# A change to a kernel

A Trainium2 kernel in Tile. Each change is traced through the code before it is run; then its result is given, and at the end why.

## The inputs

From the reference program:

~~~python
D_MODEL = 1024
BATCH = 1
SEQ = 512
DEPTH = 1
HEAD_DIM = 64
N_Q_HEADS = 8
N_KV_HEADS = 2
Q_GROUP = N_Q_HEADS // N_KV_HEADS
ATTN_WIDTH = N_Q_HEADS * HEAD_DIM
KV_WIDTH = N_KV_HEADS * HEAD_DIM
WINDOW = 128
ATTN_BLOCK = 128
ROPE_DIM = HEAD_DIM // 4
ROPE_THETA = 500000.0
N_G_HEADS = 8
G_HEAD_DIM = 64
GMLP_WIDTH = N_G_HEADS * G_HEAD_DIM
CHUNK = 128
MIX_WIDTH = ATTN_WIDTH + GMLP_WIDTH
IN_WIDTH = ATTN_WIDTH + 2 * KV_WIDTH + 2 * GMLP_WIDTH
SPLITS = (ATTN_WIDTH, ATTN_WIDTH + KV_WIDTH, ATTN_WIDTH + 2 * KV_WIDTH,
          ATTN_WIDTH + 2 * KV_WIDTH + GMLP_WIDTH)
N_EXPERTS = 32
TOP_K = 4
D_EXPERT = D_MODEL
SWIGLU_LIMIT = 7.0
SWIGLU_ALPHA = 1.702
EXPERT_BLOCK = 256
LN_EPS = 1e-5
DEEPNORM_ALPHA = (2.0 * DEPTH) ** 0.25
DEEPNORM_BETA = (8.0 * DEPTH) ** -0.25
kernel_name = "hybrid_swa_sink_gmlp_moe_deepnorm"
_first_inputs = setup_inputs
_narrow_inputs = setup_inputs
~~~

The reference program's inputs, by name, type and shape:

~~~text
x: float32 [1, 512, 1024]
positions: int32 [1, 512]
ln_in_g: float32 [1024]
ln_in_b: float32 [1024]
w_in: float32 [1, 1024, 1792]
b_in: float32 [1, 1792]
sinks: float32 [1, 8]
gn_g: float32 [1, 64]
gn_b: float32 [1, 64]
w_s: float32 [1, 8, 128, 128]
b_s: float32 [1, 8, 128]
w_out: float32 [1, 1024, 1024]
b_out: float32 [1, 1024]
ln1_g: float32 [1, 1024]
ln1_b: float32 [1, 1024]
w_router: float32 [1, 1024, 32]
b_router: float32 [1, 32]
w_gate_up: float32 [1, 32, 1024, 2048]
b_gate_up: float32 [1, 32, 2048]
w_down: float32 [1, 32, 1024, 1024]
b_down: float32 [1, 32, 1024]
ln2_g: float32 [1, 1024]
ln2_b: float32 [1, 1024]
~~~

## The kernel

This version passes the check below. Parts that the changes do not touch are left out, as marked.

~~~python
import math
from contextlib import ExitStack, contextmanager
import numpy as np
import concourse.bass as bass
import concourse.tile as tile
from concourse import mybir
from concourse._compat import with_exitstack
from concourse.masks import make_identity
F32 = mybir.dt.float32
F32R = mybir.dt.float32r
BF = mybir.dt.bfloat16
I32 = mybir.dt.int32
U32 = mybir.dt.uint32
U8 = mybir.dt.uint8
AF = mybir.ActivationFunctionType
OP = mybir.AluOpType
AX = mybir.AxisListType
PSUM = bass.MemoryType.PSUM
P = 128
D = 1024
S = 512
T = S // P
KT = D // P
HD = 64
NQ = 8
NKV = 2
E = 32
TOPK = 4
EPS = 1e-5
ALPHA = 2.0 ** 0.25
MAGIC = 12582912.0
NEG = -1e30
NRING_A = 3
NRING_B = 4
NSPLIT = 6
FM = 23
NPOOL = 6
LOOK = 4
INV_FREQ = [float(v) for v in np.float32(500000.0) ** (-np.arange(0, 16, 2, dtype=np.float32) / np.float32(16))]
def _bits(v, n):
    m, e = math.frexp(v)
    return math.ldexp(round(math.ldexp(m, n)), e - n)
# ... lines 43 to 52 left out
PIF = 3.1415925
PLAN = "L SS SS X SS SS X SS SS " + "L " * 13 + "SS SS"
@with_exitstack
def kernel_body(ctx: ExitStack, tc: tile.TileContext, x, pos, gb_in, w_in, b_in, sinks,
# ... lines 57 to 59 left out
    def rows(ap, n):
        return bass.AP(tensor=ap.tensor, offset=ap.offset, ap=[[0, P], [1, n]])
    const = ctx.enter_context(tc.tile_pool(name="const", bufs=1))
    ring = ctx.enter_context(tc.tile_pool(name="ring", bufs=NRING_A, reuse_waits="tile"))
    split = ctx.enter_context(tc.tile_pool(name="split", bufs=NSPLIT))
    dram = ctx.enter_context(tc.tile_pool(name="dram", bufs=1, space=bass.MemoryType.DRAM))
    h1d = dram.tile([S, D], F32, name="h1d")
    keep = ctx.enter_context(tc.tile_pool(name="keep", bufs=1))
    late = ExitStack()
    psp = ExitStack()
    ps = [psp.enter_context(tc.tile_pool(name="psp", bufs=1, space=PSUM))]
    def ps_pair(tag):
        return ps[0].tile([P, 2, 512], F32, name=tag)
    def ps_one():
        return ps[0].tile([P, 512], F32, name="accA", bufs=T)
    def ps_acc():
        return ps[0].tile([P, 2, 512], F32, name="acc", bufs=3)
    def ps_m():
        return ps[0].tile([P, 512], F32, name="misc", bufs=2)
    rings = [(ring, NRING_A)]
    turn = [0]
    def ring_tile(shape):
        if len(rings) == 1:
            return ring.tile(shape, F32, name="raw")
        i = turn[0]
        turn[0] = (i + 1) % (NRING_A + NRING_B)
        return rings[0 if i < NRING_A else 1][0].tile(shape, F32, name="raw")
    def load_w(src):
        raw = ring_tile([P, 4, 512])
        nc.sync.dma_start(out=raw, in_=src)
        return raw
    @contextmanager
    def in_order():
        traced = nc.cur_bb.bb.instructions
        n = len(traced)
        yield
        last = {}
        for i in traced[n:]:
            if i.engine in last:
                tc.add_manual_dep(i, last[i.engine].name, mybir.DependencyInfo(
                    mybir.DependencyClass.NoSync, mybir.DependencyReason.DATA), reason="in_order")
            last[i.engine] = i
    lo_turn = [0, 1 << 30, 3]
    def split_half(src, eng=None):
        hi = split.tile([P, 2, 512], F32R, name="hi")
        lo = split.tile([P, 2, 512], F32R, name="lo")
        nc.scalar.copy(out=hi, in_=src)
        lo_turn[0] += 1
        late_ = lo_turn[0] - lo_turn[1]
        eng = eng or nc.gpsimd if eng or 0 <= lo_turn[0] - FM < NPOOL or (lo_turn[0] % 5 in (1, 3) if late_ < 0 else late_ == lo_turn[2]) else nc.vector
        eng.tensor_sub(lo, src, hi)
        return hi, lo
    class Stream:
        def __init__(self):
            self.raw, self.parts, self.taken, self.done = [], {}, 0, 0
        def add(self, raw):
            self.raw.append(raw)
        def take(self, look=LOOK, eng=None):
            q = self.taken
            self.taken += 1
            while self.done <= q + look and self.done < 2 * len(self.raw):
                raw = self.raw[self.done // 2]
                self.parts[self.done] = split_half(raw[:, 2 * (self.done % 2):2 * (self.done % 2) + 2], eng)
                self.done += 1
            return self.parts.pop(q)
    stream = Stream()
    def neg_rsqrt(pool, dst, src, shape, scale, tag):
        w = pool.tile([P, 3] + shape, F32, name=tag, bufs=2)
        a, y, z = w[:, 0], w[:, 1], w[:, 2]
        vec = nc.vector
        vec.tensor_scalar(a, src, scale, EPS, op0=OP.mult, op1=OP.add)
# ... lines 131 to 140 left out
    def finish(pool, mv, n):
        rb = pool.tile([P, 2, n], F32, name="rb%d" % n, bufs=2)
        neg_rsqrt(pool, rb[:, 0], mv[:, :, 1], [n], 1.0, "nr%d" % n)
        nc.vector.tensor_mul(rb[:, 1], mv[:, :, 0], rb[:, 0])
        nc.vector.tensor_scalar(rb[:, 0], rb[:, 0], -1.0, None, op0=OP.mult)
        return rb[:, 0], rb[:, 1]
    ident = const.tile([P, P], F32)
    make_identity(nc, ident)
    hn = keep.tile([P, T, D], F32, name="hn")
    with ExitStack() as pc:
        def rpool(stack, name, bufs):
            return stack.enter_context(tc.tile_pool(name=name, bufs=bufs, side="right", reuse_waits="tile"))
# ... lines 153 to 160 left out
        gbt = pst.tile([16, P], F32, name="gbt")
        post = pst.tile([P, T], I32, name="post")
# ... lines 163 to 170 left out
        ones = pst.tile([P, P], F32, name="ones")
        nc.gpsimd.memset(ones, 1.0)
        mlow = pin.tile([P, P], F32, name="mlow")
        nc.gpsimd.affine_select(out=mlow, in_=ones, pattern=[[1, P]], compare_op=OP.is_ge, fill=0.0,
                                base=0, channel_multiplier=-1)
        mup = pin.tile([P, P], F32, name="mup")
        nc.gpsimd.affine_select(out=mup, in_=ones, pattern=[[-1, P]], compare_op=OP.is_gt, fill=0.0,
                                base=0, channel_multiplier=1)
        msel = pin.tile([P, P], U8, name="msel")
        tril = pin.tile([P, P], F32, name="tril")
# ... lines 181 to 183 left out
        inv = pst.tile([P, 8], F32, name="inv")
        for i in range(8):
            nc.gpsimd.memset(inv[:, i:i + 1], INV_FREQ[i])
        raw_kv = ring.tile([P, 4, 512], F32, name="raw")
# ... lines 188 to 190 left out
        bin_t = pin.tile([P, 768], F32, name="bin")
        nc.sync.dma_start(out=bin_t, in_=rows(b_in, 768))
        bg_raw = pst.tile([33, D], F32, name="bgr")
# ... lines 194 to 197 left out
        sink_t = pin.tile([P, NQ], F32, name="sink")
        bst = pin.tile([P, NQ], F32, name="bst")
        gng = pin.tile([P, HD], F32, name="gng")
        gnb = pin.tile([P, HD], F32, name="gnb")
        wst = pin.tile([P, NQ, P], F32, name="wst")
        for dst, src in ((sink_t, rows(sinks, NQ)), (bst, b_sT), (gng, rows(gn_g, HD)), (gnb, rows(gn_b, HD)), (wst, w_sT)):
# ... lines 204 to 206 left out
        bo = pin.tile([P, D], F32, name="bo")
# ... lines 208 to 215 left out
        for raw in raws:
# ... lines 217 to 219 left out
        gb = pst.tile([P, 2, KT], F32, name="gb")
        nc.vector.tensor_copy(gb.rearrange("p a k -> p (a k)"), gbp[:, 0:16])
        tT = pw.tile([P, 2, KT, S], F32R, name="tT")
        def split_T(src_p, k):
            nc.scalar.copy(out=tT[:, 0, k], in_=src_p)
            nc.vector.tensor_sub(tT[:, 1, k], src_p, tT[:, 0, k])
        def three(o, t, k, hi, lo, first, last):
            a = tT[:, 0, k, t * P:(t + 1) * P]
            b = tT[:, 1, k, t * P:(t + 1) * P]
            nc.tensor.matmul(o, lhsT=a, rhs=hi, start=first, stop=False)
            nc.tensor.matmul(o, lhsT=a, rhs=lo, start=False, stop=False)
            nc.tensor.matmul(o, lhsT=b, rhs=hi, start=False, stop=last)
        st = {}
        def bn(t, j):
            if t not in st:
                st[t] = wk.tile([P, 2, 6], F32, name="st%d" % t, bufs=1)
            nc.vector.bn_stats(st[t][:, j], hn[:, t, j * 512:(j + 1) * 512])
        def norm_in(ts):
            mv = wk.tile([P, len(ts), 2], F32, name="mv%d" % len(ts))
            for j, t in enumerate(ts):
                nc.vector.bn_aggr(mv[:, j], st[t])
            r, b = finish(wk, mv, len(ts))
            for j, t in enumerate(ts):
                nc.vector.tensor_scalar(hn[:, t], hn[:, t], r[:, j:j + 1], b[:, j:j + 1], op0=OP.mult, op1=OP.add)
        def turn_in(ts, q, eng):
# ... lines 245 to 248 left out
            hf = pst.tile([P, kn, n * P], F32, name="hf%d" % n, bufs=2)
# ... lines 250 to 266 left out
        def query(t, q):
            hi, lo = wq[q]
            for j in range(2):
                k = 2 * q + j
                three(accq[t], t, k, hi[:, j], lo[:, j], k == 0, k == KT - 1)
        def keyval(t, q):
            hi, lo = (w.rearrange("p a b -> p (a b)").rearrange("p (k n) -> p k n", n=256) for w in wkv[q])
            for j in range(4):
                k = 4 * q + j
                three(akv[:, t], t, k, hi[:, j], lo[:, j], k == 0, k == KT - 1)
        def rotary():
            posf = pst.tile([P, T], F32, name="posf")
            nc.gpsimd.tensor_copy(posf, post)
            ang = pst.tile([P, T, 8], F32, name="ang")
# ... lines 281 to 283 left out
            NA = T * 8
            trm = pst.tile([P, 3, NA], F32, name="trm")
            mq = pst.tile([P, 4, NA], F32, name="mq")
            v = nc.gpsimd
            pr = pst.tile([P, 3, NA], F32, name="pr")
            def mul_add(a, n, c):
                p = pr if len(a.shape) == 3 else pr[:, 0]
                v.tensor_scalar(p, n, c, None, op0=OP.mult)
                v.tensor_add(a, a, p)
            def rnd(dst, src, scale):
                v.tensor_scalar(dst, src, scale, MAGIC, op0=OP.mult, op1=OP.add)
                v.tensor_scalar(dst, dst, -MAGIC, None, op0=OP.add)
# ... lines 296 to 302 left out
            nred = pst.tile([P, 3, NA], F32, name="nred")
            def reduce(a, n):
                rnd(n, a, 1.0 / PI2)
                for cc in (C1, C2, C3):
                    mul_add(a, n, -cc)
# ... lines 308 to 318 left out
        with in_order():
# ... lines 320 to 330 left out
            query(0, 0)
            wq.append(stream.take(0, nc.gpsimd))
            wq.append(stream.take(0, nc.gpsimd))
            query(0, 1)
            lo = turn_in([1], 0, "v")
# ... lines 336 to 342 left out
            query(1, 0)
            wkv.append(stream.take(0, nc.vector))
            wkv.append(stream.take(0, nc.vector))
            angles = rotary()
            bn(3, 0)
# ... lines 348 to 355 left out
            sc = pin.tile([P, 2, T, 8], F32, name="sc")
# ... lines 357 to 362 left out
            bg = pin.tile([33, D], F32R, name="bg")
            nc.scalar.copy(out=bg, in_=bg_raw)
            nc.vector.tensor_sub(bg[32:33], bg_raw[32:33], bg[32:33])
            oner = pin.tile([33, P], F32R, name="oner")
            nc.scalar.copy(out=oner, in_=ones[0:33])
        p0.close()
        pa = pi.enter_context(ExitStack())
        att = rpool(pa, "att", 1)
        qk = pin.tile([P, T, 640], F32, name="qk")
        vt = pin.tile([P, T, 128], F32, name="vt")
        gu = pin.tile([P, T, 512], F32, name="gu")
        gv = pin.tile([P, T, 512], F32, name="gv")
        gvh = gv.rearrange("p t (h d) -> p t h d", d=HD)
        kT = att.tile([P, NKV, 2, S], F32R, name="kT")
        def rope(t0, c0, nh):
            ap = qk[:, t0:t0 + 2, c0:c0 + nh * HD].rearrange("p t (h d) -> p t h d", d=HD)
            sh = [P, 2, nh, 8]
            sb, cb = (sc[:, j, t0:t0 + 2, None, :].to_broadcast(sh) for j in range(2))
            r = pin.tile([P, 4] + sh[1:], F32, name="rp%d" % nh)
            a, b = ap[:, :, :, 0:8], ap[:, :, :, 8:16]
            nc.vector.tensor_mul(r[:, 0], a, cb)
            nc.vector.tensor_mul(r[:, 1], b, sb)
            nc.vector.tensor_mul(r[:, 2], b, cb)
            nc.vector.tensor_mul(r[:, 3], a, sb)
            nc.vector.tensor_sub(a, r[:, 0], r[:, 1])
            nc.vector.tensor_add(b, r[:, 2], r[:, 3])
        def bias_q(t):
            nc.vector.tensor_add(qk[:, t, 0:512], accq[t], bin_t[:, 0:512])
        def bias_kv(t):
            nc.vector.tensor_add(qk[:, t, 512:640], akv[:, t, 0:128], bin_t[:, 512:640])
            nc.vector.tensor_add(vt[:, t], akv[:, t, 128:256], bin_t[:, 640:768])
        def gating():
            for c, dst in ((512, gv), (0, gu)):
                acc = [ps_one() for _ in range(T)]
                for q in range(4):
                    hi, lo = stream.take()
                    for j in range(2):
                        k = q * 2 + j
                        for t in range(T):
                            if k == 0:
                                nc.tensor.matmul(acc[t], lhsT=oner, rhs=bg[:, c:c + 512], start=True, stop=False)
                            three(acc[t], t, k, hi[:, j], lo[:, j], False, k == KT - 1)
                            if k == KT - 1:
                                nc.scalar.activation(dst[:, t], acc[t], AF.Gelu)
                            yield
        fill = gating()
        def run(n):
            for _ in range(n):
                next(fill, None)
        H, hT_ = {}, {}
        def heads(n):
            kh = att.tile([P, NKV, 2, 2, HD], F32R, name="kh")
            kv = qk[:, n, 512:640].rearrange("p (g d) -> p g d", d=HD)
            for j in range(2):
                nc.scalar.copy(out=kh[:, :, 0, j], in_=kv)
                nc.vector.tensor_sub(kh[:, :, 1, j], kv, kh[:, :, 0, j])
            qh = att.tile([P, NQ, 2, HD], F32R, name="qh")
            qv = qk[:, n, 0:512].rearrange("p (h d) -> p h d", d=HD)
            nc.scalar.activation(qh[:, :, 0], qv, AF.Copy, scale=0.125)
            nc.vector.scalar_tensor_tensor(qh[:, :, 1], qv, 0.125, qh[:, :, 0], op0=OP.mult, op1=OP.subtract)
            H[n] = kh, qh
        def turn_k(n):
            khf = H[n][0].bitcast(F32)
            pt = ps_m()
            for g in range(NKV):
                for a in range(2):
                    i = g * 2 + a
                    nc.tensor.transpose(pt[:, i * P:(i + 1) * P], khf[:, g, a].rearrange("p a d -> p (a d)"), ident)
            nc.scalar.copy(out=kT[:, :, :, n * P:(n + 1) * P], in_=pt.rearrange("p (g a q) -> p g a q", g=2, a=2))
        def turn_q(n, g):
            qhf = H[n][1].bitcast(F32)
            pt = ps_m()
            for j in range(4):
                nc.tensor.transpose(pt[:, j * P:(j + 1) * P], qhf[:, g * 4 + j].rearrange("p a d -> p (a d)"), ident)
            qT = att.tile([P, 4, P], F32R, name="qT", bufs=2)
            nc.scalar.copy(out=qT, in_=pt.rearrange("p (h q) -> p h q", h=4))
            hT_[n, g] = qT
        A = {}
        def scores(n, g):
            sp = ps_pair("accD").rearrange("p a b -> p (a b)").rearrange("p (h j) -> p h j", j=256)
            k0, c0 = ((n - 1) * P, 0) if n else (0, P)
            for j in range(4):
                for a in range(2):
                    nc.tensor.matmul(sp[:, j, c0:256], lhsT=hT_[n, g][:, j], rhs=kT[:, g, a, k0:(n + 1) * P],
                                     start=a == 0, stop=a == 1)
            sb = att.tile([P, 4, P], F32, name="sb", bufs=2)
            if n:
                nc.scalar.copy(out=sb, in_=sp[:, :, 0:P])
            else:
                nc.gpsimd.memset(sb, NEG)
            A[n, g] = sp, sb
        def largest(n, g):
            sp, sb = A[n, g]
            nc.vector.copy_predicated(sb, msel[:, None, :].to_broadcast([P, 4, P]), sp[:, :, P:256])
            sm = att.tile([P, 5, 4], F32, name="sm", bufs=2)
            sk = sink_t[:, g * 4:g * 4 + 4]
            nc.vector.reduce_max(sm[:, 0], sb, axis=AX.X)
            nc.vector.tensor_tensor(sm[:, 0], sm[:, 0], sk, op=OP.max)
            nc.vector.tensor_scalar(sm[:, 1], sm[:, 0], -1.0, None, op0=OP.mult)
            nc.vector.tensor_add(sm[:, 2], sk, sm[:, 1])
            A[n, g] = sb, sm
        def exps(n, g):
            sb, sm = A[n, g]
            nc.scalar.activation(sm[:, 2], sm[:, 2], AF.Exp)
            for j in range(4):
                nc.scalar.activation(sb[:, j], sb[:, j], AF.Exp, bias=sm[:, 1, j:j + 1], scale=1.0,
                                     accum_out=sm[:, 3, j:j + 1])
        def turn_p(n, g):
            sb, sm = A[n, g]
            pt = ps_m()
            for j in range(4):
                nc.tensor.transpose(pt[:, j * P:(j + 1) * P], sb[:, j], ident)
            ptv = pt.rearrange("p (h q) -> p h q", h=4)
            pcur = att.tile([P, 4, P], F32, name="pcur", bufs=2)
            nc.vector.tensor_mul(pcur, ptv, mlow[:, None, :].to_broadcast([P, 4, P]))
            pprv = None
            if n:
                pprv = att.tile([P, 4, P], F32, name="pprv", bufs=2)
                nc.vector.tensor_mul(pprv, ptv, mup[:, None, :].to_broadcast([P, 4, P]))
            nc.vector.tensor_add(sm[:, 3], sm[:, 3], sm[:, 2])
            nc.vector.reciprocal(sm[:, 4], sm[:, 3])
            A[n, g] = pcur, pprv, sm
        def values(n, g):
            pcur, pprv, sm = A[n, g]
            po = ps_m()
            for j in range(4):
                if n:
                    nc.tensor.matmul(po[:, j * HD:(j + 1) * HD], lhsT=pprv[:, j],
                                     rhs=vt[:, n - 1, g * HD:(g + 1) * HD], start=True, stop=False)
                nc.tensor.matmul(po[:, j * HD:(j + 1) * HD], lhsT=pcur[:, j],
                                 rhs=vt[:, n, g * HD:(g + 1) * HD], start=not n, stop=True)
            A[n, g] = po, sm
        def weighted(n, g):
            po, sm = A.pop((n, g))
            nc.vector.tensor_tensor(qk[:, n, g * 256:(g + 1) * 256].rearrange("p (h d) -> p h d", d=HD),
                                    po[:, 0:256].rearrange("p (h d) -> p h d", d=HD),
                                    sm[:, 4, :, None].to_broadcast([P, 4, HD]), op=OP.mult)
        def gate_norm(t):
            gt = gvh[:, t:t + 2]
            gm = pin.tile([P, 2, 2, NQ], F32, name="gm")
            sq = pin.tile([P, 2, NQ, HD], F32, name="sq")
            nc.vector.reduce_sum(gm[:, 0], gt, axis=AX.X)
            nc.vector.tensor_scalar(gm[:, 0], gm[:, 0], 1.0 / HD, None, op0=OP.mult)
            nc.vector.tensor_tensor(gt, gt, gm[:, 0, :, :, None].to_broadcast([P, 2, NQ, HD]), op=OP.subtract)
            nc.scalar.activation(sq, gt, AF.Square)
            yield
            nc.vector.reduce_sum(gm[:, 1], sq, axis=AX.X)
            neg_rsqrt(pin, gm[:, 0], gm[:, 1], [2, NQ], 1.0 / HD, "nr8")
            nc.vector.scalar_tensor_tensor(gt, gt, -1.0, gm[:, 0, :, :, None].to_broadcast([P, 2, NQ, HD]),
                                           op0=OP.mult, op1=OP.mult)
            for j in range(2):
                nc.gpsimd.tensor_mul(gt[:, j], gt[:, j], gng[:, None, :].to_broadcast([P, NQ, HD]))
                nc.gpsimd.tensor_add(gt[:, j], gt[:, j], gnb[:, None, :].to_broadcast([P, NQ, HD]))
            yield
        def residual_in():
            nc.vector.tensor_scalar(gbb, gbb, ALPHA, None, op0=OP.mult)
            nc.gpsimd.tensor_add(gbb[:, 1], gbb[:, 1], bo)
            yield
            for t in range(T):
                nc.gpsimd.tensor_mul(hn[:, t], hn[:, t], gbb[:, 0])
                nc.gpsimd.tensor_add(hn[:, t], hn[:, t], gbb[:, 1])
                yield
        res = residual_in()
        gn = [gate_norm(0), gate_norm(2)]
        def slot(i):
            a, b = ((divmod(j, 2)) if 0 <= j < 2 * T else None for j in (i, i - 1))
            if b:
                turn_p(*b)
            if a:
                scores(*a)
            run(3)
            if a:
                largest(*a)
            if b:
                values(*b)
            if a:
                exps(*a)
            if b:
                weighted(*b)
            n = i // 2 + 1
            if n < T:
                if i % 2:
                    turn_k(n)
                    turn_q(n, 0)
                else:
                    heads(n)
            if a and not i % 2:
                turn_q(a[0], 1)
            run(5)
        with in_order():
            for t in (0, 1):
                bias_q(t)
# ... lines 555 to 571 left out
            for t in (2, 3):
                bias_kv(t)
            rope(2, 512, NKV)
            run(4)
            tri = nc.gpsimd.affine_select(out=wst, in_=wst, pattern=[[0, NQ], [1, P]], compare_op=OP.is_ge,
                                          fill=0.0, base=0, channel_multiplier=-1)
            for i in range(2 * T + 1):
                slot(i)
                if i >= 2:
                    next(res, None)
                if i >= 5:
                    next(gn[(i - 5) // 2], None)
            run(64)
            for g in range(2):
                pm = ps_pair("accD").rearrange("p a b -> p (a b)")
                for h in range(4 * g, 4 * g + 4):
                    pmv = pm[:, h % 4 * 256:h % 4 * 256 + 256].rearrange("p (t d) -> p t d", d=HD)
                    nc.tensor.matmul(pmv, lhsT=wst[:, h], rhs=gvh[:, :, h], start=True, stop=True)
                    gs = gu[:, :, h * HD:(h + 1) * HD]
                    nc.vector.scalar_tensor_tensor(gs, pmv, bst[:, h:h + 1], gs, op0=OP.add, op1=OP.mult)
            for _ in res:
                pass
        pa.close()
        for k in range(KT):
            pt = ps_m()
            for t in range(T):
                src = qk[:, t, k * P:(k + 1) * P] if k < 4 else gu[:, t, (k - 4) * P:(k - 3) * P]
                nc.tensor.transpose(pt[:, t * P:(t + 1) * P], src, ident)
            split_T(pt, k)
        pi.close()
        rt = ctx.enter_context(tc.tile_pool(name="rt", bufs=1, reuse_waits="tile"))
        ring_b = late.enter_context(tc.tile_pool(name="ringb", bufs=NRING_B, reuse_waits="tile"))
        rings.append((ring_b, NRING_B))
        wk2 = rpool(pc, "wk2", 2)
        l1 = [wk2.tile([P, D], F32, name="bc") for _ in range(2)]
# ... lines 607 to 609 left out
        wr = wk2.tile([P, KT, E], F32, name="wr", bufs=1)
        nc.sync.dma_start(out=wr, in_=w_router.rearrange("o (k p) e -> p (o k) e", p=P))
        brt = wk2.tile([P, E], F32, name="brt", bufs=1)
        nc.sync.dma_start(out=brt, in_=rows(b_router, E))
        wrh = wk2.tile([P, KT, 2, E], F32R, name="wrh", bufs=1)
        nc.scalar.copy(out=wrh[:, :, 0], in_=wr)
        nc.gpsimd.tensor_sub(wrh[:, :, 1], wr, wrh[:, :, 0])
        E2 = 2 * E
        def iota(tile_ap, n, base=0, cm=0):
            nc.gpsimd.iota(tile_ap, pattern=[[1, n]], base=base, channel_multiplier=cm,
                           allow_small_or_imprecise_dtypes=True)
        prow = rt.tile([P, 1], F32, name="prow")
        iota(prow, 1, cm=1)
        ie = rt.tile([P, E], F32, name="ie")
        iota(ie, E)
        slot1 = rt.tile([P, 2 * P], F32, name="slot1")
        nc.gpsimd.memset(slot1[:, 192:256], -1.0)
        iota(slot1[:, 0:192], 192, base=1)
        itok = rt.tile([P, S], F32, name="itok")
        iota(itok, S)
        oneb = rt.tile([P, P], BF, name="oneb")
        nc.gpsimd.memset(oneb, 1.0)
        before = rt.tile([P, P], BF, name="before")
        nc.gpsimd.affine_select(out=before, in_=oneb, pattern=[[1, P]], compare_op=OP.is_gt, fill=0.0,
                                base=0, channel_multiplier=-1)
        mhalf = rt.tile([P, 2, P], F32, name="mhalf")
        nc.gpsimd.memset(mhalf, 1.0)
        nc.gpsimd.memset(mhalf[:, 1, 64:P], 0.0)
        base = rt.tile([P, E], F32, name="base")
        nc.vector.tensor_scalar(base, ie, -1.0, float(E - 1), op0=OP.mult, op1=OP.add)
        nc.vector.memset(base[:, 0:1], 1.0e6)
        tmpc = rt.tile([P, 4], F32, name="tmpc")
# ... lines 642 to 648 left out
        zro = rt.tile([P, E], F32, name="zro")
        nc.gpsimd.memset(zro, 0.0)
        aux = rt.tile([P, T, E, 4], F32R, name="aux")
        aux0 = rt.tile([P, T, 4], F32R, name="aux0")
# ... lines 653 to 657 left out
        bt = rt.tile([P, D], F32R, name="bt")
        braw = wk2.tile([P, D], F32, name="braw", bufs=1)
        for j in range(4):
            nc.sync.dma_start(out=braw[j * E:(j + 1) * E], in_=b_gu[0, :, j // 2 * D:j // 2 * D + D])
        acc = [ps_one() for _ in range(T)]
        def first_half(t, k, hi, lo):
            three(acc[t], t, k, hi[:, k % 2], lo[:, k % 2], k == 0, k == KT - 1)
        for q in range(2):
            hi, lo = stream.take()
            for k in (2 * q, 2 * q + 1):
                for t in range(T):
                    first_half(t, k, hi, lo)
        sp2 = [stream.take(5 - q) for q in range(6)]
        G = keep.tile([P, T, E], F32, name="G")
        M2 = rt.tile([P, T, 4, E], BF, name="M2")
        for t in range(T):
            for k in range(4, KT):
                first_half(t, k, *sp2[(k - 4) // 2])
            o = ps_one() if t else ps_pair("accD")[:, 0]
            for k in range(KT):
                hi, lo = sp2[2 + k // 2]
                three(o, t, k, hi[:, k % 2], lo[:, k % 2], k == 0, k == KT - 1)
            q = wk2.tile([P, 4], F32, name="q1")
            for c, a in enumerate((acc[t], o)):
                h = hn[:, t, c * 512:(c + 1) * 512]
                nc.vector.scalar_tensor_tensor(h, a, 1.0, h, op0=OP.mult, op1=OP.add, accum_out=q[:, c:c + 1])
            nc.vector.tensor_scalar(q[:, 2:3], q[:, 0:1], q[:, 1:2], -1.0 / D, op0=OP.add, op1=OP.mult)
            junk = wk2.tile([P, D], BF, name="junk", bufs=1)
# ... lines 686 to 689 left out
            hT = wk2.tile([P, 2, KT, P], F32R, name="hT", bufs=1)
# ... lines 691 to 696 left out
            for c in range(2):
                pt = ps_m()
                for j in range(4):
                    k = c * 4 + j
                    nc.tensor.transpose(pt[:, j * P:(j + 1) * P], hn[:, t, k * P:(k + 1) * P], ident)
                pv = pt.rearrange("p (k q) -> p k q", k=4)
                ks = slice(c * 4, c * 4 + 4)
                nc.scalar.copy(out=hT[:, 0, ks], in_=pv)
                nc.vector.tensor_sub(hT[:, 1, ks], pv, hT[:, 0, ks])
                for k in range(c * 4, c * 4 + 4):
                    nc.tensor.matmul(pl[:, 0:2 * E], lhsT=hT[:, 0, k], rhs=wrh[:, k].rearrange("p a e -> p (a e)"),
                                     start=k == 0, stop=False)
                    nc.tensor.matmul(pl[:, 0:E], lhsT=hT[:, 1, k], rhs=wrh[:, k, 0], start=False, stop=k == KT - 1)
            lg = wk.tile([P, E], F32, name="lg")
            nc.vector.tensor_add(lg, pl[:, 0:E], brt)
            nc.vector.tensor_add(lg, lg, pl[:, E:2 * E])
            m8 = wk.tile([P, 8], F32, name="m8")
            i8 = wk.tile([P, 8], U32, name="i8")
            tk = wk.tile([P, 4, 4], F32, name="tk")
# ... lines 716 to 721 left out
            eq = wk.tile([P, 4, E], F32, name="eq")
# ... lines 723 to 729 left out
            if t == 1:
                nc.scalar.copy(out=bt, in_=braw)
                for j in (1, 3):
                    nc.gpsimd.tensor_sub(bt[j * E:(j + 1) * E], braw[j * E:(j + 1) * E], bt[j * E:(j + 1) * E])
    psp.close()
    ps[0] = ctx.enter_context(tc.tile_pool(name="ps", bufs=1, space=PSUM, reuse_waits="tile"))
    moe = late.enter_context(tc.tile_pool(name="moe", bufs=1, reuse_waits="tile"))
    mw = late.enter_context(tc.tile_pool(name="mw", bufs=2, reuse_waits="tile"))
# ... lines 738 to 741 left out
    steps = []
    for i, w in enumerate(words):
        if i == 0:
            steps.append((0, "L", 0))
# ... lines 746 to 752 left out
    for r, w, _ in steps:
        cap[r] = {"X": 192, "L": 128, "S": 64}[w]
    pp = ps_m()
    for t in range(T):
        o = pp[:, t * E:(t + 1) * E]
        nc.tensor.matmul(o, lhsT=before, rhs=M2[:, t, 0], start=True, stop=t == 0)
        for u in range(t):
            nc.tensor.matmul(o, lhsT=oneb, rhs=M2[:, u, 0], start=False, stop=u == t - 1)
    tab = moe.tile([P, 3, T, E], F32R, name="tab")
# ... lines 762 to 767 left out
    vpos = moe.tile([P, T, E], F32, name="vpos")
    perm = moe.tile([P, E], F32, name="perm")
    permr = moe.tile([E, E], F32R, name="permr")
    order = keep.tile([1, E], I32, name="order")
    over = keep.tile([1, E + 1], I32, name="over")
    god = dram.tile([P, T, E], F32, name="god")
    def routing():
# ... lines 775 to 782 left out
        cc = moe.tile([P, 2], F32, name="cc")
        nc.vector.tensor_copy(cc[:, 0:1], pc_[:, 0:1])
        nc.vector.scalar_tensor_tensor(cc[:, 1:2], cc[:, 0:1], float(E), tmpc[:, 2:3], op0=OP.mult, op1=OP.add)
        rowk = moe.tile([P, E], F32, name="rowk")
# ... lines 787 to 794 left out
    def tables():
        trt = mw.tile([E, 3, S], F32R, name="y")
# ... lines 797 to 807 left out
        pv = pg[:, 0:3 * T * E].rearrange("p (j t e) -> p j t e", j=3, t=T)
# ... lines 809 to 812 left out
        capr = mw.tile([P, E], F32, name="capr", bufs=1)
# ... lines 814 to 817 left out
        gover = mw.tile([P, T, E], F32, name="sh", bufs=1)
        nc.vector.tensor_tensor(gover, vpos, capr[:, None, :].to_broadcast([P, T, E]), op=OP.is_gt)
        ovs = mw.tile([P, E], F32, name="capr2", bufs=1)
# ... lines 821 to 824 left out
        ovt = mw.tile([1, 1], F32, name="ovt", bufs=1)
        nc.vector.reduce_sum(ovt, pg[0:1, 0:E], axis=AX.X)
        nc.vector.tensor_copy(over[:, E:E + 1], ovt)
        gsum = mw.tile([P, T, E], F32, name="oh", bufs=1)
# ... lines 829 to 832 left out
    def residual():
        wdn = mw.tile([3 * E, S], F32R, name="sh", bufs=1)
        braw = mw.tile([3 * E, D], F32, name="sg")
        for j in range(3):
            nc.gpsimd.dma_start(out=braw[j * E:(j + 1) * E], in_=b_dn[0])
        bdn = mw.tile([3 * E, D], F32R, name="y")
        nc.scalar.copy(out=bdn, in_=braw)
        nc.vector.tensor_sub(bdn[E:E2], braw[E:E2], bdn[E:E2])
        gl = mw.tile([P, T, 3, E], F32, name="oh", bufs=1)
# ... lines 842 to 858 left out
    def expert(i):
        r = steps[i][0]
        if i == 0:
            return 0
        if r not in regs:
            regs[r] = nc.sync.value_load(order[0:1, r:r + 1], min_val=0, max_val=E - 1)
        return regs[r]
    def fetch(i, j):
        e = expert(i)
        raw = ring_tile([P, 4, 512])
        sel = e if i == 0 else bass.ds(e, 1)
        if j < 8:
            c, k = divmod(j, 4)
            src = guv[0, e, k, :, :, c] if i == 0 else guv[0, sel, k, :, :, c].rearrange("o p q g j -> p (o q) g j")
            nc.sync.dma_start(out=raw.rearrange("p (q g) j -> p q g j", g=2), in_=src)
        else:
            src = dnv[0, e, j - 8] if i == 0 else dnv[0, sel, j - 8].rearrange("o p n -> p (o n)")
            nc.sync.dma_start(out=raw.rearrange("p a b -> p (a b)"), in_=src)
        stream.add(raw)
    def fetch_cols(i, c):
        raw = ring_tile([P, 4, 512])
        for j in range(2):
            src = dnv[0, bass.ds(expert(i), 1), 2 + j].rearrange("o p (q d) -> p (o q) d", q=2)
            nc.sync.dma_start(out=raw[:, 2 * j:2 * j + 2], in_=src[:, :, c * 512:(c + 1) * 512])
        stream.add(raw)
    XT, XG, SL, YH = {}, {}, {}, {}
    def prep(u):
        r, off, pair = u
        first = u == (0, 0, False)
        oh = mw.tile([P, T, P], F32R, name="oh", bufs=1)
# ... lines 889 to 901 left out
        sl = mw.tile([P, 4], F32, name="sl", bufs=5)
        idx = mw.tile([P, 1], I32, name="idx", bufs=2)
# ... lines 904 to 909 left out
        xg = mw.tile([P, D], F32, name="xg", bufs=1)
# ... lines 911 to 914 left out
    def prep_t(u):
        pair = u[2]
        xg = XG.pop(u)
        xT = mw.tile([P, KT, 2, P], F32R, name="xT")
        XT[u] = xT
        for c in range(2):
            pt = ps_m()
            for j in range(4):
                k = c * 4 + j
                nc.tensor.transpose(pt[:, j * P:(j + 1) * P], pick(xg, k), ident)
            split_pair(xT, c, pt, pair)
            yield
    def pick(ap, k):
        a = (k // 2) * 2 * P + k % 2
        return ap[:, a:a + 2 * P - 1:2]
    def split_pair(dst, c, pt, pair):
        ks = slice(c * 4, c * 4 + 4)
        if pair:
            pv = pt.rearrange("p (k m s) -> p k m s", k=4, m=2)
            dv = dst[:, ks].rearrange("p k m (a s) -> p k m a s", a=2)
            nc.scalar.copy(out=dv[:, :, :, 0], in_=pv)
            nc.vector.tensor_sub(dv[:, :, :, 1], pv, dv[:, :, :, 0])
        else:
            pv = pt.rearrange("p (k s) -> p k s", k=4)
            nc.scalar.copy(out=dst[:, ks, 0], in_=pv)
            nc.vector.tensor_sub(dst[:, ks, 1], pv, dst[:, ks, 0])
    def scatter(u):
        sh = mw.tile([P, S], F32R, name="sh", bufs=1)
# ... lines 943 to 955 left out
    def pump():
        clock[0] += 1
        for ent in side:
            if ent[1] <= clock[0]:
                try:
                    ent[1] = clock[0] + (next(ent[0]) or 0)
                except StopIteration:
                    side.remove(ent)
                    return pump()
                return
    def drain(g):
        for _ in g:
            pass
    def drain_all():
        while side:
            drain(side.pop(0)[0])
    def chain(gs):
        for g in gs:
            yield from g
    def units(i):
        r, w, m = steps[i]
        if w == "X":
            return [(r, 0, False), (r, P, True)]
        if w == "L":
            return [(r, 0, False)]
        return [(r - m, 0, True)]
    def mms(outs, src, pair, hs, ls, first, last):
        for o, h, l in zip(outs, hs, ls):
            st = src[0]
            nc.tensor.matmul(o, lhsT=st, rhs=h, start=first, stop=False)
            nc.tensor.matmul(o, lhsT=st, rhs=l, start=False, stop=last and pair)
        if not pair:
            for o, h in zip(outs, hs):
                nc.tensor.matmul(o, lhsT=src[1], rhs=h, start=False, stop=last)
    first = prep((0, 0, False))
# ... lines 991 to 995 left out
    NS = len(steps)
# ... lines 997 to 1005 left out
    def fetch_next():
        if todo:
            i, j = todo.pop(0)
            if i < NS - 1 or j < 10:
                fetch(i, j)
            else:
                fetch_cols(i, j - 10)
    for _ in range(12):
        fetch_next()
    state = {}
    def begin(i):
        r, w, m = steps[i]
        us = units(i)
        sels = {}
        for pair in sorted({u[2] for u in us}):
            sels[pair] = mw.tile([P, P], F32R, name="sel%d" % pair, bufs=1)
            nc.vector.tensor_scalar(sels[pair], mhalf[:, int(pair)], perm[:, r:r + 1], None, op0=OP.mult)
        state[i] = dict(us=us, sels=sels, pend=[], hT={}, dn=None)
# ... lines 1024 to 1026 left out
    def load_group(u):
        n = groups.index(u)
        if u not in XG:
            yield from prep(u)
            yield 6
        yield from prep_t(u)
        if n + 1 < len(groups):
            yield from prep(groups[n + 1])
# ... lines 1035 to 1037 left out
        w, (_, w1, m1) = steps[i][1], steps[i + 1]
# ... lines 1039 to 1048 left out
    def swiglu(i, accs, c):
        r, w, m = steps[i]
        st = state[i]
        for u, acc in zip(st["us"], accs):
            pair = u[2]
            n_ = 64 if pair else P
            g = mw.tile([P, 2, 512], F32, name="sg")
# ... lines 1056 to 1065 left out
            def tr(u=u, g=g, pair=pair, n_=n_):
                pt = ps_m()
                for j in range(4):
                    nc.tensor.transpose(pt[:, j * n_:(j + 1) * n_], pick(g[0:n_, 1], j), ident[0:n_, 0:n_])
                pv = pt[:, 0:4 * n_].rearrange("p (k s) -> p k s", k=4)
                d = [mw.tile([P, 4, P], F32R, name="hT%d" % c, bufs=3) for _ in range(1 if pair else 2)]
                st["hT"][u, c] = d
                hi, lo = (d[0][:, :, 0:64], d[0][:, :, 64:128]) if pair else d
                nc.scalar.copy(out=hi, in_=pv)
                nc.vector.tensor_sub(lo, pv, hi)
# ... lines 1076 to 1084 left out
        waiting = st if c else state.get(i - 1, {"pend": []})
# ... lines 1086 to 1120 left out
    def settle(left=0):
        while len(scat) > left:
            ent = scat.pop(0)
            if ent in side:
                side.remove(ent)
                drain(ent[0])
    def output(i, u, a, y, c, end=False):
        m = steps[i][2]
        h = slice(0, P)
        if u[2]:
            h, o = slice(m * 64, m * 64 + 64), slice(64 - m * 64, 128 - m * 64)
            if end:
                ys = mw.tile([P, 1, 512], F32, name="sg")
            else:
                ys = mw.tile([P, 1, 512], F32, name="ys", bufs=1)
# ... lines 1136 to 1141 left out
    def y_tile(i, u):
        if steps[i][1:] != ("S", 1):
            settle(1)
            YH[u] = mw.tile([P, 2, 2, 512], F32R, name="y")
        return YH[u]
    def outputs(i):
        for u, a in zip(state[i]["us"], state[i]["dn"]):
            y = y_tile(i, u)
            for c in (slice(0, 1), slice(1, 2)) if u[2] else (slice(0, 2),):
                output(i, u, a[:, c], y, c)
            if steps[i][1:] != ("S", 0):
                scat.append([scatter(u), 0])
                side.append(scat[-1])
        state.pop(i - 1, None)
    ov = out.rearrange("o (t p) d -> p (o t) d", p=P)
    def norm_params():
        gb2 = ring.tile([P, 4, 512], F32, name="raw").rearrange("p a b -> p (a b)").rearrange("p (a d) -> p a d", d=D)
        nc.sync.dma_start(out=gb2[:, 0], in_=rows(ln2_g, D))
        nc.sync.dma_start(out=gb2[:, 1], in_=rows(ln2_b, D))
        nc.gpsimd.tensor_scalar(gb2[:, 0], gb2[:, 0], -1.0, None, op0=OP.mult)
        return gb2
    def norm_out(sums, gb2):
        q = rt.tile([P, 2, T], F32, name="q2")
        zs = [ring.tile([P, 4, 512], F32, name="raw") for _ in range(2)]
# ... lines 1166 to 1171 left out
        for ts in ((0, 1), (2, 3)):
# ... lines 1173 to 1187 left out
    def ending():
# ... lines 1189 to 1195 left out
        sh = mw.tile([P, S], F32R, name="sh", bufs=1)
        nc.vector.tensor_scalar(sh, itok, SL[u][:, 0:1], None, op0=OP.is_equal)
        acc, y = st["dn"], y_tile(i, u)
        n = 64 if u[2] and u[1] else P
        sums = rt.tile([P, T, 2], F32, name="sum2")
        def place(t, c):
            pt = ps_m()
            for j in range(2):
                nc.tensor.matmul(pt, lhsT=sh[0:n, t * P:(t + 1) * P], rhs=y[0:n, j, c], start=j == 0, stop=j == 1)
            h = hn[:, t, c * 512:(c + 1) * 512]
            nc.vector.scalar_tensor_tensor(h, pt, 1.0, h, op0=OP.mult, op1=OP.add, accum_out=sums[:, t, c:c + 1])
# ... lines 1207 to 1241 left out
    some = nc.values_load(over[0:1, E:E + 1], min_val=0, max_val=S * TOPK)
    with tc.If(some > 0), ExitStack() as po:
        ob = po.enter_context(tc.tile_pool(name="ob", bufs=1))
        ow = po.enter_context(tc.tile_pool(name="ow", bufs=2))
        xa = ob.tile([P, 2, KT, S], F32R, name="xa")
        ha = ob.tile([P, 2, KT, S], F32R, name="ha")
        for t in range(T):
            xt = ow.tile([P, D], F32, name="xt")
# ... lines 1250 to 1257 left out
        with tc.For_i(0, E, 1) as rv:
            more = nc.values_load(over[0:1, bass.ds(rv, 1)], min_val=0, max_val=S)
            with tc.If(more > 0):
                ev = nc.sync.value_load(order[0:1, bass.ds(rv, 1)], min_val=0, max_val=E - 1)
                gcol = ow.tile([P, T], F32, name="gcol")
                nc.sync.dma_start(out=gcol, in_=god[:, :, bass.ds(rv, 1)].rearrange("p t o -> p (t o)"))
                def dense(src, c, k, raw_src, accs):
                    raw = ow.tile([P, 512], F32, name="raw2")
                    nc.sync.dma_start(out=raw.rearrange("p (g j) -> p g j", j=raw_src.shape[-1]), in_=raw_src)
                    hi = ow.tile([P, 512], F32R, name="hi2")
                    lo = ow.tile([P, 512], F32R, name="lo2")
# ... lines 1269 to 1276 left out
                for c in range(4):
                    br = ow.tile([P, 2, 256], F32, name="br")
# ... lines 1279 to 1283 left out
                    for t in range(T):
                        g = ow.tile([P, 2, 256], F32, name="g2")
# ... lines 1286 to 1305 left out
        sums = ob.tile([P, T, 2], F32, name="sums")
        nc.vector.reduce_sum(sums, hn.rearrange("p t (c d) -> p t c d", c=2), axis=AX.X)
        norm_out(sums, norm_params())
_OUT = (1, 512, 1024)
def _layout(i):
    i = {k: np.asarray(v) for k, v in i.items()}
    a = {
        "x": i["x"], "pos": i["positions"].reshape(T, P).T,
        "gb_in": np.concatenate([i["ln_in_g"].reshape(KT, P), i["ln_in_b"].reshape(KT, P)]),
        "w_in": i["w_in"], "b_in": i["b_in"], "sinks": i["sinks"], "gn_g": i["gn_g"], "gn_b": i["gn_b"],
        "w_sT": i["w_s"][0].transpose(2, 0, 1), "b_sT": i["b_s"][0].T,
        "w_out": i["w_out"], "b_out": i["b_out"], "ln1_g": i["ln1_g"], "ln1_b": i["ln1_b"],
        "w_router": i["w_router"], "b_router": i["b_router"], "w_gu": i["w_gate_up"], "b_gu": i["b_gate_up"],
        "w_dn": i["w_down"], "b_dn": i["b_down"], "ln2_g": i["ln2_g"], "ln2_b": i["ln2_b"],
    }
    return {k: np.ascontiguousarray(v) for k, v in a.items()}
def kernel(**inputs):
# ... lines 1323 to 1326 left out
    for name, a in _layout(inputs).items():
        arrays[f"in_{name}_dram"] = a
        args.append(nc.dram_tensor(f"in_{name}_dram", a.shape, mybir.dt.from_np(a.dtype), kind="ExternalInput").ap())
    args.append(nc.dram_tensor("out_0_dram", _OUT, F32, kind="ExternalOutput").ap())
# ... lines 1331 to 1335 left out
~~~

## The check

Each version is built for the chip and then run in the instruction-level simulator with its race detector on. The run must end, and the outputs must be finite and agree with the reference within bounds. A version can fail by a data race, a semaphore race, a deadlock, NaN or inf, wrong values, a read of memory that it has not written, or a refusal by the build. The simulator fills memory that was never written with NaN and refuses most reads of bytes that still belong to an earlier tile. Tile gives a tile its slot at its first write; tiles of one tag take their slots in the order in which the code first writes them, while other ready work may be reordered; a deadlock over slots is found when the kernel is built.

## Change 1, to the kernel above

~~~diff
--- before.py
+++ after.py
@@ -35,6 +35,9 @@
 NSPLIT = 6
 FM = 23
 NPOOL = 6
+PRE = 2
+F1 = 3
+F2 = 6
 LOOK = 4
 INV_FREQ = [float(v) for v in np.float32(500000.0) ** (-np.arange(0, 16, 2, dtype=np.float32) / np.float32(16))]
 def _bits(v, n):
@@ -405,6 +408,38 @@
                             if k == KT - 1:
                                 nc.scalar.activation(dst[:, t], acc[t], AF.Gelu)
                             yield
+            acc = [ps_one() for _ in range(T)]
+            parts = [stream.take(3 - q) for q in range(2)]
+            first.extend((acc, parts))
+            for t in range(3):
+                turn_out(t, 0)
+                yield
+            for t in range(3):
+                for k in range(4):
+                    out_half(t, k)
+                    yield
+        first = []
+        def spatial(g):
+            pm = ps_pair("accD").rearrange("p a b -> p (a b)")
+            pmv = [pm[:, j * 256:j * 256 + 256].rearrange("p (t d) -> p t d", d=HD) for j in range(4)]
+            for j in range(4):
+                nc.tensor.matmul(pmv[j], lhsT=wst[:, 4 * g + j], rhs=gvh[:, :, 4 * g + j], start=True, stop=True)
+            for j in range(4):
+                h = 4 * g + j
+                gs = gu[:, :, h * HD:(h + 1) * HD]
+                nc.vector.scalar_tensor_tensor(gs, pmv[j], bst[:, h:h + 1], gs, op0=OP.add, op1=OP.mult)
+        def turn_out(t, k0):
+            src = gu if k0 else qk
+            pt = ps_m()
+            for k in range(4):
+                nc.tensor.transpose(pt[:, k * P:(k + 1) * P], src[:, t, k * P:(k + 1) * P], ident)
+            pv = pt.rearrange("p (k q) -> p k q", k=4)
+            ks, ts = slice(k0, k0 + 4), slice(t * P, (t + 1) * P)
+            nc.scalar.copy(out=tT[:, 0, ks, ts], in_=pv)
+            nc.vector.tensor_sub(tT[:, 1, ks, ts], pv, tT[:, 0, ks, ts])
+        def out_half(t, k, parts=None):
+            hi, lo = (parts or first[1])[k % 4 // 2]
+            three(first[0][t], t, k, hi[:, k % 2], lo[:, k % 2], k == 0, k == KT - 1)
         fill = gating()
         def run(n):
             for _ in range(n):
@@ -530,7 +565,7 @@
                 turn_p(*b)
             if a:
                 scores(*a)
-            run(3)
+            run(F1)
             if a:
                 largest(*a)
             if b:
@@ -548,7 +583,9 @@
                     heads(n)
             if a and not i % 2:
                 turn_q(a[0], 1)
-            run(5)
+            if i >= 2 * T - 1:
+                spatial(i - 2 * T + 1)
+            run(F2)
         with in_order():
             for t in (0, 1):
                 bias_q(t)
@@ -572,32 +609,26 @@
             for t in (2, 3):
                 bias_kv(t)
             rope(2, 512, NKV)
-            run(4)
+            run(PRE)
             tri = nc.gpsimd.affine_select(out=wst, in_=wst, pattern=[[0, NQ], [1, P]], compare_op=OP.is_ge,
                                           fill=0.0, base=0, channel_multiplier=-1)
             for i in range(2 * T + 1):
                 slot(i)
-                if i >= 2:
+                if i < 3:
                     next(res, None)
-                if i >= 5:
-                    next(gn[(i - 5) // 2], None)
+                elif i < 7:
+                    next(gn[(i - 3) // 2], None)
+                else:
+                    next(res, None)
+            turn_out(3, 0)
             run(64)
-            for g in range(2):
-                pm = ps_pair("accD").rearrange("p a b -> p (a b)")
-                for h in range(4 * g, 4 * g + 4):
-                    pmv = pm[:, h % 4 * 256:h % 4 * 256 + 256].rearrange("p (t d) -> p t d", d=HD)
-                    nc.tensor.matmul(pmv, lhsT=wst[:, h], rhs=gvh[:, :, h], start=True, stop=True)
-                    gs = gu[:, :, h * HD:(h + 1) * HD]
-                    nc.vector.scalar_tensor_tensor(gs, pmv, bst[:, h:h + 1], gs, op0=OP.add, op1=OP.mult)
+            for k in range(4):
+                out_half(3, k)
+            for t in range(T):
+                turn_out(t, 4)
             for _ in res:
                 pass
         pa.close()
-        for k in range(KT):
-            pt = ps_m()
-            for t in range(T):
-                src = qk[:, t, k * P:(k + 1) * P] if k < 4 else gu[:, t, (k - 4) * P:(k - 3) * P]
-                nc.tensor.transpose(pt[:, t * P:(t + 1) * P], src, ident)
-            split_T(pt, k)
         pi.close()
         rt = ctx.enter_context(tc.tile_pool(name="rt", bufs=1, reuse_waits="tile"))
         ring_b = late.enter_context(tc.tile_pool(name="ringb", bufs=NRING_B, reuse_waits="tile"))
@@ -659,26 +690,18 @@
         braw = wk2.tile([P, D], F32, name="braw", bufs=1)
         for j in range(4):
             nc.sync.dma_start(out=braw[j * E:(j + 1) * E], in_=b_gu[0, :, j // 2 * D:j // 2 * D + D])
-        acc = [ps_one() for _ in range(T)]
-        def first_half(t, k, hi, lo):
-            three(acc[t], t, k, hi[:, k % 2], lo[:, k % 2], k == 0, k == KT - 1)
-        for q in range(2):
-            hi, lo = stream.take()
-            for k in (2 * q, 2 * q + 1):
-                for t in range(T):
-                    first_half(t, k, hi, lo)
         sp2 = [stream.take(5 - q) for q in range(6)]
         G = keep.tile([P, T, E], F32, name="G")
         M2 = rt.tile([P, T, 4, E], BF, name="M2")
         for t in range(T):
             for k in range(4, KT):
-                first_half(t, k, *sp2[(k - 4) // 2])
+                out_half(t, k, sp2)
             o = ps_one() if t else ps_pair("accD")[:, 0]
             for k in range(KT):
                 hi, lo = sp2[2 + k // 2]
                 three(o, t, k, hi[:, k % 2], lo[:, k % 2], k == 0, k == KT - 1)
             q = wk2.tile([P, 4], F32, name="q1")
-            for c, a in enumerate((acc[t], o)):
+            for c, a in enumerate((first[0][t], o)):
                 h = hn[:, t, c * 512:(c + 1) * 512]
                 nc.vector.scalar_tensor_tensor(h, a, 1.0, h, op0=OP.mult, op1=OP.add, accum_out=q[:, c:c + 1])
             nc.vector.tensor_scalar(q[:, 2:3], q[:, 0:1], q[:, 1:2], -1.0 / D, op0=OP.add, op1=OP.mult)
~~~

### Trace

1. The hunks, in order.
- Constants `PRE = 2`, `F1 = 3`, `F2 = 6`.
- `gating()` gains a tail: four `accA` tiles, two `stream.take`, three `turn_out(t, 0)`, twelve `out_half`. New names are `first`, `spatial`, `turn_out` and `out_half`.
- `slot`: `run(3)` becomes `run(F1)`, `run(5)` becomes `run(F2)`, and `spatial(i - 7)` comes at i = 7 and 8.
- Driver: `run(4)` becomes `run(PRE)`, `res` and `gn` are stepped at other trips, `turn_out(3, 0)`, `out_half(3, k)` and `turn_out(t, 4)` follow. The old spatial loop and the old `split_T` loop go.
- Router part: `first_half` and its two takes go, `out_half(t, k, sp2)` and `first[0][t]` replace them.

2. Unit count of the filler. The two old passes give 2·4·2·4 = 64 yields. The tail adds 3 + 12, so 79 in all. Printed calls are 2 + 9·9 = 83, then `run(64)`. Lines 555 to 571 are left out and may hold further `run` calls; call their number h. The generator is exhausted in any case before `out_half(3, k)`, so `first[0]` and `first[1]` exist by then.

3. Does `spatial(0)` read `gu` before Gelu wrote it? The last `gu` activation is in call 64. Before `spatial(0)` in slot 7 come 2 + 63 + 3 = 68 + h calls. All four `gu[:, t]` are traced. `spatial(1)` in slot 8 is later still.

4. Is `gv` normalized by then? `(i - 3) // 2` gives gn[0] at i = 3, 4 and gn[1] at i = 5, 6, two steps each, which covers both halves of `gate_norm`. At the end of slot 3 there are 2 + 36 = 38 + h calls, and the `gv` activations are calls 29 to 32. The last gpsimd add on `gv` is traced after slot 6, ahead of `spatial(0)`. `tri` masked `wst` before slot 0.

5. `res` has five yields. It is stepped at i = 0, 1, 2, 7, 8, then drained: scale once, then t = 0 to 3. `gbb` and `bo` are first used two slots earlier than before, but the printed loop between holds no load of them, so their writers were traced before slot 0.

6. `turn_out(t, 0)` reads `qk[:, t, 0:512]`, which must already hold attention output. `weighted(n, g)` runs in slot 2n + g + 1. For t = 0 that ends in slot 2, for t = 1 in slot 4, for t = 2 in slot 6. The three transposes are calls 65, 66 and 67. By `weighted(2, 1)` in slot 6, 2 + 54 + 3 = 59 + h calls have gone by. With h = 0, call 65 is the last of slot 6 and calls 66, 67 fall in slot 7. For t = 2 the order holds while h is at most 7; beyond that old query values would be transposed. The printed lines show no such call, and h is not known. For t = 3 the transpose comes after slot 8, behind `weighted(3, 1)`.

7. Does the early write of `tT` destroy the gating operand? `turn_out` overwrites `tT[:, :, 0:4, ts]`, which `three` reads as transposed input. The tail begins after the `for c, dst` loop has traced its last matmul, so Tile records a write after those reads. `turn_out(t, 4)` fills k = 4 to 7 for all four t after both `spatial` calls, before `out_half(t, k, sp2)` reads them. Shapes agree: `pv` is [128, 4, 128], as is `tT[:, 0, ks, ts]`.

8. Split slots. With first gating index g, the last gating take is g+7 with look 4, so halves through g+11 are already split, provided the output weights are in `stream.raw`; the adds are on lines left out. The takes of g+8 (look 3) and g+9 (look 2) reach g+11 both times, so they add no split. The first `sp2` take, g+10 with look 5, splits g+12 to g+15, which with 6 buffers reuse g+6 to g+9. The readers of g+8 and g+9 are `out_half(t, 0..3)`, all traced earlier. No slot cycle follows. `k % 4 // 2` selects sp2[0] for k = 4, 5 and sp2[1] for 6, 7, as `(k - 4) // 2` did.

9. PSUM space: accA 4, accD 2, misc 2 banks, all 8. The new `accA` tiles take over from the `gu` accumulators, whose readers end at call 64. They stay open until the router part. `o` for t = 0 uses accD, and for t = 1 it takes the bank of `first[0][0]`, read just before. Each accumulator fills its own bank, so no other start clears its written bits (the Trainium skill, PSUM page: `first_mm` clears bits over the whole bank). k = 0 starts and k = 7 stops.

10. Could misc or accD deadlock under `in_order`? In slot 7: `turn_p`, two `turn_out` in `run(3)`, then `values`. Every misc tile has its readers traced before the next two are first written; between `values` and `weighted` only `exps` runs. accD of `scores(3, 1)` is last read in `largest(3, 1)`, before `spatial(0)`. All edges point backward in code order.

11. `spatial` issues four matmuls before any read, and j = 0, 1 share a bank. The second start clears bits, not data, says the PSUM page of the Trainium skill, and neither region accumulates again. The vector read waits on the matmuls through Tile's bank-level dependencies.

12. Is the name `first` rebound too soon? `first = prep((0, 0, False))` comes after the last `out_half`. `three`, `mms` and `prep` use local ones. No printed reader of the removed `acc` or `first_half` remains.

13. Operand rules: `turn_out` pairs one PSUM input with one SBUF input on Vector, and gpsimd touches no PSUM. No SBUF tile is added, and `tT` is still read after `pi.close()` as before.

14. Forecast. No fault follows from the printed lines. The riskiest access is `turn_out(2, 0)` reading `qk[:, 2]`, closed by the 59 + h calls ahead of `weighted(2, 1)` against unit 67; the remaining doubt is the unprinted `run` calls, which would show as wrong values. A pass is expected.

Verdict before the run: it passes the check (chance of passing: 77 in 100).

### Result

The version passed the check.

## Why change 1 passed

A near version deadlocked:

~~~text
DeadlockException: Deadlock detected!
Tile hi_1628 (needed by I-1630, InstTensorCopy from kernel.py::109) is waiting for a slot of tag 'hi' (without tag= or offset=, a tile's tag is its name) of pool 'split' (bufs=6); all of that tag's slots are held by hi_1011, hi_1071, hi_1177, hi_1267, hi_1620, hi_1624.
Tile accD_1394 (needed by I-1395, InstMatmult from kernel.py::421) is waiting for a slot of tag 'accD' (without tag= or offset=, a tile's tag is its name) of pool 'psp' (bufs=1); all of that tag's slots are held by accD_1369.
[cut]
~~~

From that version to this one:

~~~diff
--- before.py
+++ after.py
@@ -415,12 +415,4 @@
                 turn_out(t, 0)
                 yield
-            for g in range(2):
-                pm = ps_pair("accD").rearrange("p a b -> p (a b)")
-                for h in range(4 * g, 4 * g + 4):
-                    pmv = pm[:, h % 4 * 256:h % 4 * 256 + 256].rearrange("p (t d) -> p t d", d=HD)
-                    nc.tensor.matmul(pmv, lhsT=wst[:, h], rhs=gvh[:, :, h], start=True, stop=True)
-                    gs = gu[:, :, h * HD:(h + 1) * HD]
-                    nc.vector.scalar_tensor_tensor(gs, pmv, bst[:, h:h + 1], gs, op0=OP.add, op1=OP.mult)
-                    yield
             for t in range(3):
                 for k in range(4):
@@ -428,4 +420,13 @@
                     yield
         first = []
+        def spatial(g):
+            pm = ps_pair("accD").rearrange("p a b -> p (a b)")
+            pmv = [pm[:, j * 256:j * 256 + 256].rearrange("p (t d) -> p t d", d=HD) for j in range(4)]
+            for j in range(4):
+                nc.tensor.matmul(pmv[j], lhsT=wst[:, 4 * g + j], rhs=gvh[:, :, 4 * g + j], start=True, stop=True)
+            for j in range(4):
+                h = 4 * g + j
+                gs = gu[:, :, h * HD:(h + 1) * HD]
+                nc.vector.scalar_tensor_tensor(gs, pmv[j], bst[:, h:h + 1], gs, op0=OP.add, op1=OP.mult)
         def turn_out(t, k0):
             src = gu if k0 else qk
@@ -583,4 +584,6 @@
             if a and not i % 2:
                 turn_q(a[0], 1)
+            if i >= 2 * T - 1:
+                spatial(i - 2 * T + 1)
             run(F2)
         with in_order():
~~~

The narrowest place is tag `accD` of pool `psp`, with `bufs=1`. `scores` takes it and its last reader, `largest`, is traced after `run(F1)`. While `scores` holds it, nothing inside `run(F1)` may take `accD` and read it on Vector ahead of `largest`.

The near version put the spatial matmuls in `gating()`. With no further filler calls, 2 + 7·9 = 65 precede slot 7, so its `run(F1)` makes calls 66 to 68: two `turn_out` and the first spatial matmul.

The ids fit, if tiles and instructions share one counter (likely): `accD_1369`, eight matmuls, `sb` and its copy reach 1379. Two `turn_out` of seven ids reach 1393, and then come `accD_1394` and I-1395. The new tile waits for `largest(3, 1)`. That read stands behind filler work through `in_order()`, whose per-engine edges close the cycle. The message prints the slot wait; the `largest` side is likely. The `hi` line looks like a consequence: six halves are held while their later readers cannot run.

Here `if i >= 2 * T - 1: spatial(i - 2 * T + 1)` stands after `largest`, so the old pair's readers are already traced. In slot 8 there is no `scores`. Each `spatial` also traces all its readers before it returns. The deciding rule, that a single slot must be released by readers that can run before the next first write, comes from the message and the task's slot rule.

On a chip. No chip run of this version is shown, and a pass in the simulator leaves that open.

The trace in hindsight. The forecast was right. Step 10 decided it: `accD` of `scores(3, 1)` is last read in `largest(3, 1)`, before `spatial(0)`.

Recounted: 64 + 15 = 79 units, 83 printed calls, 59 + h calls before `weighted(2, 1)`, and h at most 7 for the order. Step 6 left h open because calls may stand on left-out lines; the near version's ids fit h = 0, and the pass agrees. Step 8's count also fits the message: four halves plus two new ones are held, and the next waits. Step 14 ranked `turn_out(2, 0)` as riskiest, while the near version broke at the `accD` place. Step 5's writers of `gbb` and `bo`, and step 8's adds to the stream, rested on left-out lines.

To carry over. When work that takes a single-buffer PSUM tag is moved into a filler generator or a pipeline slot under forced per-engine order, count the filler calls and check that its first write cannot fall between the current holder's first write and that holder's last reader.
